# A change to a kernel

A Trainium2 kernel in raw Bass. Each change is traced through the code before it is run; then its result is given, and at the end why.

## The inputs

From the reference program:

~~~python
D_MODEL = 1024
BATCH = 1
SEQ = 256
DEPTH = 2
DEC_BATCH = 8
DEC_SEQ = 8
PAST_LEN = 1024
PAGE_SIZE = 128
N_MIXERS = 2
N_GDN_LAYERS = (DEPTH + 1) // 2
N_NSA_LAYERS = DEPTH // 2
RMS_EPS = 1e-6
GDN_QK_HEADS = 8
GDN_V_HEADS = 16
GDN_DK = 128
GDN_DV = 128
GDN_QK_DIM = GDN_QK_HEADS * GDN_DK
GDN_V_DIM = GDN_V_HEADS * GDN_DV
GDN_CONV_CH = 2 * GDN_QK_DIM + GDN_V_DIM
GDN_CONV_W = 4
GDN_CHUNK = 64
GDN_PROJ = GDN_CONV_CH + GDN_V_DIM + 2 * GDN_V_HEADS
NSA_HEADS = 16
NSA_KV_GROUPS = 4
NSA_GROUP_SIZE = NSA_HEADS // NSA_KV_GROUPS
NSA_DH = 64
NSA_Q_DIM = NSA_HEADS * NSA_DH
NSA_KV_DIM = NSA_KV_GROUPS * NSA_DH
NSA_N_KV = 6
NSA_N_GATES = 3
NSA_PROJ = NSA_Q_DIM + NSA_N_KV * NSA_KV_DIM + NSA_N_GATES * NSA_HEADS
CMP_STRIDE = 16
CMP_LEN = 2 * CMP_STRIDE
CMP_HIDDEN = 256
SEL_BLOCK = 64
SEL_TOPN = 8
WINDOW = 512
NSA_Q_BLOCK = 64
NEG_INF = -1e30
FORCE_SCORE = 1e9
D_FF = 2816
FFN_CONV_W = 3
kernel_name = "hybrid_gdn_nsa_convffn_step"
~~~

The reference program's inputs, by name, type and shape:

~~~text
x_prompt: float32 [1, 256, 1024]
x_sample: float32 [8, 8, 1024]
cache_nsa_kv: float32 [1, 80, 128, 4, 4, 64]
cache_nsa_win: float32 [1, 8, 512, 2, 4, 64]
state_gdn_s: float32 [1, 8, 16, 128, 128]
state_gdn_conv: float32 [1, 8, 3, 4096]
state_ffn_conv: float32 [2, 8, 2, 2816]
page_table: int32 [8, 8]
gdn_norm: float32 [1, 1024]
gdn_w_in: float32 [1, 1024, 6176]
gdn_conv_w: float32 [1, 4, 4096]
gdn_a_log: float32 [1, 16]
gdn_dt_bias: float32 [1, 16]
gdn_out_norm: float32 [1, 128]
gdn_w_out: float32 [1, 2048, 1024]
nsa_norm: float32 [1, 1024]
nsa_w_in: float32 [1, 1024, 2608]
nsa_cmp_pe: float32 [1, 2, 32, 64]
nsa_cmp_w1: float32 [1, 2, 32, 64, 256]
nsa_cmp_w2: float32 [1, 2, 256, 64]
nsa_w_out: float32 [1, 1024, 1024]
ffn_norm: float32 [2, 1024]
ffn_w_up: float32 [2, 1024, 5632]
ffn_conv_w: float32 [2, 3, 2816]
ffn_w_down: float32 [2, 2816, 1024]
final_norm: float32 [1024]
~~~

## The kernel

This version passes the check below. Parts that the changes do not touch are left out, as marked.

~~~python
from contextlib import ExitStack
import numpy as np
import concourse.bass as bass
from concourse import mybir
ALU = mybir.AluOpType
ACT = mybir.ActivationFunctionType
F32 = mybir.dt.float32
F32R = mybir.dt.float32r
I32 = mybir.dt.int32
AX = mybir.AxisListType
P = 128
D = 1024
KD = D // P
TP, NB, TQ = 256, 8, 8
# ... lines 15 to 35 left out
STRIDE, CLEN, CHID = 16, 32, 256
NSUB = PAST // STRIDE
NCMP = NSUB - 1
PSUB = TP // STRIDE
PCMP = PSUB - 1
SELB, TOPN = 64, 8
# ... lines 42 to 61 left out
def constants():
    parts, where, at = [], {}, 0
# ... lines 64 to 116 left out
    for s in range(NB):
        ok = (k[None, :] // TQ == s) & (k[None, :] % TQ <= t[:, None] % TQ)
# ... lines 119 to 135 left out
        self.sem, self.order, self.at, self.first = sem, order, 0, len(order) if lag else 1 if loop else 0
        self.index = {name: n for n, name in enumerate(order)}
        assert len(self.index) == len(order)
    def step(self, name):
        assert self.order[self.at] == name, (name, self.order[self.at])
        self.at = (self.at + 1) % len(self.order)
        return 1
    def count(self, name, it=0):
        return it * len(self.order) + self.index[name] + 1 + self.first
    def all_before(self, it, extra=0):
        return it * len(self.order) + extra + self.first
class Space:
    def __init__(self, low, high, cut, size):
        self.low, self.high, self.cut, self.size, self.at = low, high, cut, size, 0
    def take(self, *dims, parts=P, off=None):
        n = int(np.prod(dims))
        if off is None:
            off = self.at
            self.at += n
        assert off + n <= self.size and (off >= self.cut or off + n <= self.cut), (off, n)
        ap = self.high[0:parts, off - self.cut:off - self.cut + n] if off >= self.cut else self.low[0:parts, off:off + n]
        return shaped(ap, dims)
# ... lines 158 to 164 left out
def build(nc, ins, outs, where, base_cols):
    ctx = ExitStack()
    with ctx:
        def sem(name):
            return ctx.enter_context(nc.semaphore(name))
        def steps(name, order, loop=False, lag=False):
            return Steps(sem(name), order, loop, lag)
# ... lines 172 to 176 left out
        psum = ctx.enter_context(nc.psum_tensor("psum", [P, 8, 512], F32))
        space = Space(sbuf_low, sbuf_high, cut, size)
# ... lines 179 to 188 left out
        ident, ones = const("ident"), const("ones")
# ... lines 190 to 205 left out
        xpg_at = space.at = cut
# ... lines 207 to 241 left out
        space.at = phase
# ... lines 243 to 255 left out
        for half in range(2):
# ... lines 257 to 274 left out
        def pe_start(pe):
# ... lines 276 to 290 left out
            pe.wait_ge(act_steps.sem, act_steps.count("g5"))
            turn(8)
            pe.wait_ge(rows_in, 16 * 7)
            pe.wait_ge(dve_steps.sem, dve_steps.count("g6"))
# ... lines 295 to 297 left out
            pe.wait_ge(act_steps.sem, act_steps.count("g7"))
# ... lines 299 to 310 left out
        def act_start(act):
# ... lines 312 to 320 left out
            for k in range(KD):
                act.wait_ge(dve_steps.sem, dve_steps.count(f"scaled{k}"))
                act.copy(hT_rounded[:, k, :], g_low(k)).then_inc(x_hi, 1)
# ... lines 324 to 328 left out
        def dve_start(dve):
# ... lines 330 to 336 left out
            def add_squares(c):
                sq = hT[:, :, CHUNKS[c]]
                dve.wait_ge(act_steps.sem, act_steps.count(f"square{c}"))
                dve.tensor_tensor(sq[:, 0:4], sq[:, 0:4], sq[:, 4:8], ALU.add).then_inc(dve_steps.sem, dve_steps.step(f"half{c}"))
                dve.wait_ge(dve_steps.sem, dve_steps.count(f"half{c}"))
# ... lines 342 to 355 left out
            dve.wait_ge(dve_steps.sem, dve_steps.count("g6"))
# ... lines 357 to 437 left out
        def stream(sp, name, source, only=None):
# ... lines 439 to 460 left out
        def high_part(act, name, i, j, kn, free=False):
# ... lines 462 to 466 left out
            act.copy(dst[:, 0:kn * P], slot(w)[:, 0:kn * P]).then_inc(hi_done, 1)
# ... lines 468 to 548 left out
        space.at = phase
        qkv = space.take(NCT, T)
        z = space.take(VH, T)
        core = space.at
# ... lines 553 to 585 left out
        def act_gdn_in(act):
# ... lines 587 to 590 left out
            def copy_rows(g):
                act.wait_ge(tails_turned, g + 1)
                act.copy(conv_rows[:, 1024 * g:1024 * g + 1024].rearrange("p (a b) -> p a b", a=2), psum[0:27, 4:6, :]).then_inc(rows_copied, 1)
            act.wait_ge(small_in, 16 * 4)
            act.copy(w_ab_hi, w_ab).then_inc(ab_split, 1)
# ... lines 596 to 613 left out
            for j in range(NCT, 48):
# ... lines 615 to 618 left out
                act.activation(z[:, j - NCT, :], bank("gdn_in", u, l)[:, 0:T], ACT.Silu).then_inc(lane_free[l], 1)
# ... lines 620 to 624 left out
        def pool_gdn_in(pool):
            pool.wait_ge(S1["act"].sem, S1["act"].count("g8"))
# ... lines 627 to 645 left out
        space.at = core
        rows4 = space.take(4, T, parts=VH)
        gtok = space.take(3, 4, VH)
# ... lines 649 to 681 left out
        def dve_gates(dve):
            dve_steps, act_steps = S4["dve"], S4["act"]
            dve.memset(gtok, 0.0).then_inc(dve_steps.sem, dve_steps.step("pad"))
# ... lines 685 to 690 left out
            dve.tensor_scalar(gx[0], gx[0], 1.0, None, ALU.add).then_inc(dve_steps.sem, dve_steps.step("den"))
            dve.wait_ge(dve_steps.sem, dve_steps.count("den"))
# ... lines 693 to 723 left out
            dve.tensor_copy(gtok[:, 0:2], turned[:, 0:2]).then_inc(dve_steps.sem, dve_steps.step("tok"))
            dve.tensor_copy(gtok[TS:P, 2, C_N, :], turned[TS:P, 2, C_N, :])
            dve.tensor_copy(gtok[0:TS, 2], turned[0:TS, 2]).then_inc(dve_steps.sem, dve_steps.step("toks"))
        def pe_gates(pe):
# ... lines 728 to 734 left out
            def spread(j):
                if j >= 4:
                    pe.wait_ge(dve_steps.sem, dve_steps.count(f"out{j - 4}"))
                pe.matmul(psum[:, j % 4, 0:T], ident[0:VH, j:j + 1].to_broadcast([VH, P]), inv_qk, start=True, stop=True).then_inc(
# ... lines 739 to 748 left out
            pe.matmul(psum[TS:P, 5, at:at + VH], gx[1][:, TP:T], ident[0:VH, 0:VH], start=True, stop=True).then_inc(S4["pe"].sem, S4["pe"].step("turned"))
            pe_bias_products(pe)
        space.at = scratch
# ... lines 752 to 778 left out
        both = lambda names: [f"{x}{h}" for x in names for h in range(2)]
# ... lines 780 to 792 left out
        at = idle_at
# ... lines 794 to 797 left out
        TURNED = 3
# ... lines 799 to 880 left out
        def hidden_part(pe, u, v, m, t, half):
            if t == 0 and half == 0:
                pe.wait_ge(C["act"].sem, C["act"].count(f"c{m}", u))
            blocks = turned[m % TURNED].rearrange("p (x n) -> p x n", x=8)[:, :, half:half + NCMP]
# ... lines 885 to 917 left out
        def hidden_silu(act, u, v, t):
            act.wait_ge(C["pe"].sem, C["pe"].count("h0" if t == 0 else "u7", u))
            act.wait_ge(C["pe"].sem, C["pe"].count("o", u - 1))
            act.activation(cmp_hid[t], psum[:, H_BANK[t], 0:4 * NC2], ACT.Silu, bias=pe_bias[:, 2 * v + t:2 * v + t + 1]).then_inc(C["act"].sem, C["act"].step(f"h{t}"))
# ... lines 922 to 943 left out
        def pe_core_pair(pe, i, v):
# ... lines 945 to 975 left out
            for k in range(1, SMALL):
                blocks_of = [(h, c) for h in range(2) for c in range(3 if k < 3 else 2)]
                for name, bank, a, b, ready in (("cp", B_BANK[0], at_c, X_c, "x0" if k == 1 else f"cy{k - 1}"), ("cx", B_BANK[1], Y_c, P_c, f"cp{k}")):
                    pe.wait_ge(dve_steps.sem, dve_steps.count(ready, i))
                    pe.matmul(psum[0:32, bank, 4 * P - 8:4 * P], compact[1 if name == "cp" else 3][:, 0:32], ident[:, 0:8], start=True, stop=True)
                    for h, c in blocks_of:
                        for q in range(4):
                            r = slice(32 * q, 32 * q + 32)
# ... lines 984 to 1017 left out
            for h in range(2):
                pe.wait_ge(act_steps.sem, act_steps.count(f"v{h}", i))
                pe.wait_ge(dve_steps.sem, dve_steps.count(f"p{LEVELS - 1}{h}", i))
                for u in range(3):
                    last = pe.transpose(psum[:, A_BANK[h], u * P:(u + 1) * P], hd[h]["v"][:, u * P:(u + 1) * P], ident)
# ... lines 1023 to 1035 left out
            for h in range(2):
# ... lines 1037 to 1039 left out
                pe.matmul(psum[:, A_BANK[h], 0:P], d["Y"][:, 0:P], d["R"][:, 0, :], start=True, stop=True)
                last = pe.matmul(psum[0:TS, A_BANK[h], P:2 * P], d["Y"][0:TS, TP:T], d["R"][0:TS, 2, :], start=True, stop=True)
# ... lines 1042 to 1052 left out
                pe.matmul(psum[:, B_BANK[h], P:2 * P], kS[:, P:2 * P], d["S"][:, 0, :], start=True, stop=True).then_inc(pe_steps.sem, pe_steps.step(f"ks1{h}"))
            fill(24, 26)
            for h in range(2):
                d = hd[h]
                pe.wait_ge(dve_steps.sem, dve_steps.count(f"r1{h}", i))
                pe.matmul(psum[:, B_BANK[h], 2 * P:3 * P], d["Y"][:, P:2 * P], d["R"][:, 1, :], start=True, stop=True).then_inc(pe_steps.sem, pe_steps.step(f"v1{h}"))
# ... lines 1059 to 1071 left out
            for h in range(2):
# ... lines 1073 to 1076 left out
                for x, b in ((0, A_BANK[h]), (1, B_BANK[h])):
                    r = slice(32 * x, 32 * x + 32)
# ... lines 1079 to 1081 left out
        def act_core(act):
# ... lines 1083 to 1088 left out
            act.copy(bias_rows, psum[:, 6, 0:CHID]).then_inc(bias_act, 1)
            act.wait_ge(bias_pe, 2)
            act.copy(pe_bias, psum[:, 4, 0:4]).then_inc(bias_act, 1)
# ... lines 1092 to 1097 left out
        def take(act, i, x):
            if x == "k":
                return act.copy(kS[:, 0:T], one(qkv[:, bass.ds(QKH + i, 1), :]))
            return act.copy(qS, one(qkv[:, bass.ds(i, 1), :]))
        def act_core_pair(act, g, i, v):
# ... lines 1103 to 1105 left out
            for h in range(2):
                act.copy(hd[h]["v"][:, 0:T], one(qkv[:, bass.ds(2 * QKH + 2 * i + h, 1), :])).then_inc(act_steps.sem, act_steps.step(f"v{h}"))
            act.wait_ge(pe_steps.sem, pe_steps.count("ktok", i))
            act.copy(ktok, psum[:, B_BANK[1], 0:W3].rearrange("p (u c) -> p u c", u=3)).then_inc(act_steps.sem, act_steps.step("ktok"))
# ... lines 1110 to 1119 left out
            for h in range(2):
                for u in range(3):
                    last = act.activation(hd[h]["kdec"][:, u, :], ktok[:, u, :], ACT.Copy, scale=gtok[:, u, C_E, bass.ds(2 * i + h, 1)])
# ... lines 1123 to 1125 left out
            for h in range(2):
                act.wait_ge(pe_steps.sem, pe_steps.count(f"vtok{h}", i))
                for u in range(3):
                    r = P if u < 2 else TS
                    last = act.activation(hd[h]["R"][0:r, u, :], psum[0:r, A_BANK[h], u * P:(u + 1) * P], ACT.Copy,
                                          scale=gtok[0:r, u, C_B, bass.ds(2 * i + h, 1)])
                last.then_inc(act_steps.sem, act_steps.step(f"r{h}"))
            for h in range(2):
                act.wait_ge(pe_steps.sem, pe_steps.count(f"ks{h}", i))
                act.activation(hd[h]["vn"][TS:P, 2, :], psum[TS:P, B_BANK[h], 3 * P:4 * P], ACT.Copy,
                               scale=gtok[TS:P, 2, C_N, bass.ds(2 * i + h, 1)]).then_inc(act_steps.sem, act_steps.step(f"qs{h}"))
            copy_turned_rows(act, i, 6)
            copy_turned_rows(act, i, 7)
            for h in range(2):
                act.wait_ge(pe_steps.sem, pe_steps.count(f"o{h}", i))
                act.copy(one(o_heads[:, bass.ds(2 * i + h, 1), :]), psum[:, A_BANK[h], 0:T]).then_inc(act_steps.sem, act_steps.step(f"o{h}"))
# ... lines 1142 to 1147 left out
        def rows_of(dve, i, h):
            return dve.tensor_scalar(row_src[h], rows4[:, 0:2, :], ident[0:VH, bass.ds(2 * i + h, 1)], None, ALU.mult)
        def dve_core(dve):
# ... lines 1151 to 1159 left out
            for h in hd:
                dve.tensor_copy(h["qkd"][TS:P, TP:T], ident[TS:P, TS:P]).then_inc(pads, 1)
            col = lambda parts, u, c, i, h: gtok[0:parts, u, c, bass.ds(2 * i + h, 1)]
            with dve.Fori(0, QKH) as i:
# ... lines 1164 to 1179 left out
                    dve.tensor_tensor(hd[h]["at"][:, 0:TP], psum[:, GQ_BANK, 0:TP], hd[h]["dec"][:, 0:TP], ALU.mult)
                    dve.tensor_tensor(hd[h]["at"][:, TP:T], psum[:, A_BANK[0], G_COLS], hd[h]["dec"][:, TP:T], ALU.mult).then_inc(dve_steps.sem, dve_steps.step(f"at1{h}"))
                dve.wait_ge(dve_steps.sem, dve_steps.count("at11", i))
                for q in range(4):
                    r = slice(32 * q, 32 * q + 32)
# ... lines 1185 to 1196 left out
                    dve.tensor_tensor(hd[h]["at"][:, 0:T], hd[h]["at"][:, 0:T], hd[h]["bts"][:, 0:T], ALU.mult).then_inc(dve_steps.sem, dve_steps.step(f"at2{h}"))
# ... lines 1198 to 1230 left out
                        dve.tensor_tensor(pair(hd[h]["P"][:, 0:n]), pair(psum[:, A_BANK[h], 0:n]),
                                          const(f"level{k}").unsqueeze(1).to_broadcast([P, 2, P]), ALU.mult).then_inc(dve_steps.sem, dve_steps.step(f"p{k}{h}"))
# ... lines 1233 to 1238 left out
                for h in range(2):
                    dve.wait_ge(pe_steps.sem, pe_steps.count(f"ks{h}", i))
                    dve.wait_ge(act_steps.sem, act_steps.count(f"r{h}", i))
                    dve.scalar_tensor_tensor(out=hd[h]["R"][0:TS, 2, :], in0=psum[0:TS, B_BANK[h], 3 * P:4 * P], scalar=col(TS, 2, C_N, i, h),
                                                    in1=hd[h]["R"][0:TS, 2, :], op0=ALU.mult, op1=ALU.add).then_inc(dve_steps.sem, dve_steps.step(f"rs{h}"))
# ... lines 1244 to 1250 left out
                    dve.tensor_copy(hd[h]["S"][:, 0, :], psum[:, B_BANK[h], 0:P]).then_inc(dve_steps.sem, dve_steps.step(f"s1{h}"))
                for h in range(2):
                    dve.wait_ge(pe_steps.sem, pe_steps.count(f"ks1{h}", i))
                    dve.scalar_tensor_tensor(out=hd[h]["R"][:, 1, :], in0=psum[:, B_BANK[h], P:2 * P], scalar=col(P, 1, C_N, i, h),
                                                    in1=hd[h]["R"][:, 1, :], op0=ALU.mult, op1=ALU.add).then_inc(dve_steps.sem, dve_steps.step(f"r1{h}"))
# ... lines 1256 to 1262 left out
                    dve.scalar_tensor_tensor(out=hd[h]["S"][:, 1, :], in0=hd[h]["S"][:, 0, :], scalar=hd[h]["egc"][:, TP - 1:TP],
                                                    in1=psum[:, B_BANK[h], 3 * P:4 * P], op0=ALU.mult, op1=ALU.add).then_inc(dve_steps.sem, dve_steps.step(f"s2{h}"))
# ... lines 1265 to 1300 left out
        space.at = scratch
# ... lines 1302 to 1304 left out
        S6 = dict(pe=steps("gate_norm_pe", [f"sum{g}" for g in range(8)] + [f"wide{j}" for j in range(VH)]),
                  act=steps("gate_norm_act", [f"sq{g}" for g in range(8)] + ["root"]),
                  dve=steps("gate_norm_dve", [f"gated{g}" for g in range(4)] + ["inv"] + [f"out{j}" for j in range(VH)]))
        o_hi = rounded("gated_high", o_heads)
        o_lo = rounded("gated_low", z)
        def act_gate_norm(act):
# ... lines 1311 to 1318 left out
            for j in range(VH):
                act.wait_ge(S6["dve"].sem, S6["dve"].count(f"out{j}"))
                act.copy(o_hi[:, j, :], z[:, j, :]).then_inc(x_hi, 1)
# ... lines 1322 to 1324 left out
        def pe_gate_norm(pe):
# ... lines 1326 to 1332 left out
            for j in range(VH):
                if j >= 4:
                    pe.wait_ge(S6["dve"].sem, S6["dve"].count(f"out{j - 4}"))
                pe.matmul(psum[:, SPREAD_BANKS[j % 4], 0:T], ident[0:VH, j:j + 1].to_broadcast([VH, P]), inv16, start=True, stop=True).then_inc(
                    S6["pe"].sem, S6["pe"].step(f"wide{j}"))
        def dve_gate_norm(dve):
# ... lines 1339 to 1341 left out
            for g in range(4):
                gate, o = z[:, 4 * g:4 * g + 4, :], o_heads[:, 4 * g:4 * g + 4, :]
                dve.scalar_tensor_tensor(out=gate, in0=o, scalar=out_norm, in1=gate, op0=ALU.mult, op1=ALU.mult).then_inc(
# ... lines 1345 to 1368 left out
        def ffn_stage(l, norm, next_norm):
# ... lines 1370 to 1378 left out
            rows = space.take(FF, parts=18, off=dead)
# ... lines 1380 to 1386 left out
            tap_done = steps(f"ffn{l}_first_tap", [f"tap{u}" for u in range(NFT)])
            silu_done = steps(f"ffn{l}_silu", [f"silu{u}" for u in range(NFT)])
            conv_done = steps(f"ffn{l}_conv", [x for u in range(NFT) for x in conv_steps(f"{u}", FP)])
            product_done = steps(f"ffn{l}_product", [f"product{u}" for u in range(NFT)])
# ... lines 1391 to 1398 left out
            def pe(eng):
                def unit(i, j, from_tile=None):
                    multiply_unit(eng, up, i, j, tile, h_high, lambda k: low_rounded[:, k, :], KD, from_tile=from_tile)
                def turn_tail(i, j, done):
# ... lines 1403 to 1405 left out
                    ins_ = eng.transpose(psum[0:nt, 4, j * P:(j + 1) * P], tails[:, j, 0:nt], ident)
# ... lines 1407 to 1427 left out
            def act(eng):
# ... lines 1429 to 1434 left out
                def hidden_high(u):
                    eng.wait_ge(product_done.sem, product_done.count(f"product{u}"))
                    eng.copy(hidden_hi[:, u, :], hid[:, u, :]).then_inc(x_hi, 1)
                def copy_rows(g, n):
                    eng.wait_ge(tails_turned, g + 1)
                    eng.copy(rows[:, 512 * g:512 * g + n * P], psum[0:nt, 4, 0:n * P]).then_inc(rows_copied, 1)
# ... lines 1441 to 1519 left out
            return dict(pe=pe, act=act, dve=dve, pool=pool, source=source)
        def nsa_stages():
# ... lines 1522 to 1534 left out
            ckT_p = space.take(2, PCMP)
            cv_p = space.take(KV_DIM, parts=PCMP)
# ... lines 1537 to 1551 left out
            out_lo = rounded("o_low", space.take(KD, T, off=att_at))
            w_gate_hi = space.take(KD, 3 * HEADS, off=after_rows_s + KD * T)
            assert after_rows_s + KD * (T + 3 * HEADS) <= hi_at
            w_gate_lo, w_gate_hi = rounded("w_gate_low", w_gate), rounded("w_gate_high", w_gate_hi)
            out_hi = rounded("o_high", space.take(KD, T, off=after_rows_s))
            gate_scaled = sem("gates_scaled")
            gate_done, wg_in, gate_split = sem("gates_product"), sem("gate_columns_in"), sem("gate_columns_split")
            K_SEL, V_SEL, K_WIN, V_WIN = (slice(x * KV_DIM, (x + 1) * KV_DIM) for x in (2, 3, 4, 5))
# ... lines 1560 to 1583 left out
            def act_in(act):
                act.wait_ge(wg_in, 16)
                act.copy(w_gate_hi, w_gate).then_inc(gate_split, 1)
# ... lines 1587 to 1599 left out
                        if l == 0 and n + 2 < 10:
                            low_part(dve, "nsa_in", n + 2, KD * 2)
                dve.wait_ge(gate_done, 1)
                dve.tensor_tensor(gates48, psum[0:48, 6, 0:T], rinv[0:48, :], ALU.mult).then_inc(gate_scaled, 1)
            def load_w1_again(pool, v):
                pool.dma_start(w1_again[v], ins["nsa_cmp_w1"][0, v].rearrange("s d h -> (s d) h").rearrange("(c p) h -> p c h", p=P)).then_inc(w1_again_in[v], 16)
            def pool_in(pool):
                pool.wait_ge(unit_done, UNITS["nsa_in"][0])
                pool.dma_start(w_gate, ins["nsa_w_in"][0].rearrange("(k p) n -> p k n", p=P)[:, :, Q_DIM + NKV * KV_DIM:]).then_inc(wg_in, 16)
                pool.dma_start(att, ins["tables"][:, base_cols:base_cols + n_tab]).then_inc(att_in, 16)
                pool.dma_start(w2, ins["nsa_cmp_w2"][0].rearrange("v (t p) d -> p (v t) d", p=P)).then_inc(att_in, 16)
                load_w1_again(pool, 0)
                pool.wait_ge(gate_split, 1)
                pool.tensor_tensor(w_gate_lo, w_gate, w_gate_hi, ALU.subtract).then_inc(gate_split, 1)
                pool.wait_ge(att_in, 32)
            space.at = work
            rows_at = after_rows_s - NKV * KV_DIM
            assert rows_at + 16 * CHID <= after_rows_s + KD * T
            w1_again = [space.take(16, CHID, off=rows_at), space.take(16, CHID)]
            sub = space.take(2, 8, 4 * PSUB)
            after_sub = space.at
            k_sel = space.take(NPG, KV_DIM)
            k_win = space.take(WIN // P, KV_DIM)
            after_k = space.at
            k_in, kw_in = sem("sample_k_in"), sem("sample_k_window_in")
            kv_rows = ins["cache_nsa_kv"].rearrange("l g s c j d -> (l g) s (c j d)")
            win_rows = ins["cache_nsa_win"].rearrange("l b (t p) c j d -> (l b) p t (c j d)", p=P)
            def load_keys(pool, it, pages_free=None, window_free=None):
                pages = [pool.value_load(pages_sb[0:1, bass.ds(NPG * it + g, 1)], min_val=0, max_val=NPOOL - 1) for g in range(NPG)]
                if pages_free is not None:
                    pages_free()
                for g in range(NPG):
                    src = kv_rows[bass.ds(pages[g], 1)].rearrange("o s c -> (o s) c")
                    pool.dma_start(k_sel[:, g, :], src[:, K_SEL]).then_inc(k_in, 16)
                w = win_rows[bass.ds(it, 1)].rearrange("o p t c -> (o p) t c")
                if window_free is not None:
# ... lines 1636 to 1645 stand in the diff
            def pe_rows(pe):
# ... lines 1647 to 1672 stand in the diff
                    for t in range(2):
                        h0 = 64 * (g % 2)
                        last = pe.matmul(psum[h0:h0 + DH, 0, (g // 2) * PCMP:(g // 2 + 1) * PCMP], w2[:, t, :],
                                         hid_p[:, 0, t * 60 + g * PCMP:t * 60 + (g + 1) * PCMP], start=(t == 0), stop=(t == 1))
                last.then_inc(pe_steps.sem, pe_steps.step("ok"))
                pe.wait_ge(act_steps.sem, act_steps.count("hv"))
                for g in range(4):
                    for t in range(2):
# ... lines 1681 to 1692 stand in the diff
                    for g in range(4):
                        for s2 in range(2):
                            if s2 == (kind == "act"):
                                src = kvT[64 * (g % 2):64 * (g % 2) + DH, 2 * kv + g // 2, 0:TP].rearrange("p (n m s) -> p m n s", m=8, s=2)[:, :, :, s2]
                                dst = sub[64 * s2:64 * s2 + DH, kv, :, g * PSUB:(g + 1) * PSUB]
                                (eng.tensor_copy if kind == "dve" else eng.copy)(dst, src).then_inc(R[kind].sem, R[kind].step(f"sub{n}"))
                                n += 1
            def act_rows(act):
                act_steps, pe_steps = R["act"], R["pe"]
# ... lines 1702 to 1721 stand in the diff
                dve.wait_ge(dve_steps.sem, dve_steps.count("den"))
                dve.reciprocal(gates48, gates48).then_inc(dve_steps.sem, dve_steps.step("gate"))
                for n, (tb, rows, q) in enumerate(groups):
                    if n % 2 == 0:
                        dve.wait_ge(pe_steps.sem, pe_steps.count(f"g{n}"))
                        dve.tensor_copy(rows_dst(tb, rows, q), psum[0:rows, n % 4, :]).then_inc(dve_steps.sem, dve_steps.step(f"g{n}"))
                dve.wait_ge(pe_steps.sem, pe_steps.count("gt"))
                gt = psum[:, 4, 0:3 * 48].rearrange("p (a b) -> p a b", a=3)
                for t in range(2):
                    for h in range(2):
                        dve.tensor_copy(gate_pairs[:, h].rearrange("p (g r t c) -> p g r t c", g=2, r=4, t=2)[:, :, :, t, :],
                                        gt[:, t, :].rearrange("p (g h r c) -> p g h r c", g=2, h=2, r=4)[:, :, h])
                dve.tensor_copy(gate_p[0:TS, 2, :], gt[0:TS, 2, :]).then_inc(dve_steps.sem, dve_steps.step("gtok"))
                dve.wait_ge(dve_steps.sem, dve_steps.count("gtok"))
                dve.tensor_tensor(gate_wide, gate_p[0:TS, 2, :].unsqueeze(1).to_broadcast([TS, NB, 48]),
                                         const("tok_seq", TS).unsqueeze(2).to_broadcast([TS, NB, 48]), ALU.mult).then_inc(dve_steps.sem, dve_steps.step("gwide"))
                dve.wait_ge(pe_steps.sem, pe_steps.count("gw"))
                dve.tensor_tensor(gate_pick, psum[:, 5, 0:NB * 48].rearrange("p (b c) -> p b c", b=NB),
                                         table("own_head").unsqueeze(1).to_broadcast([P, NB, 48]), ALU.mult).then_inc(dve_steps.sem, dve_steps.step("gpick"))
                dve.wait_ge(dve_steps.sem, dve_steps.count("gpick"))
                dve.tensor_reduce(gate_s, gate_pick.rearrange("p b (h c) -> p b c h", c=3), AX.X, ALU.add).then_inc(dve_steps.sem, dve_steps.step("gsum"))
                dve.wait_ge(pe_steps.sem, pe_steps.count("ok"))
                dve.tensor_copy(ckT_p, psum[:, 0, 0:2 * PCMP].rearrange("p (a b) -> p a b", a=2)).then_inc(dve_steps.sem, dve_steps.step("k"))
                dve.wait_ge(pe_steps.sem, pe_steps.count("ov"))
                dve.tensor_copy(cv_p, psum[0:PCMP, 1, 0:KV_DIM]).then_inc(dve_steps.sem, dve_steps.step("v"))
            def pool_rows(pool):
                load_w1_again(pool, 1)
                pool.dma_start(ckT, ck_dram).then_inc(cmp_in, 16)
                pool.dma_start(cv, cv_dram).then_inc(cmp_in, 16)
                pool.wait_ge(R["dve"].sem, R["dve"].count("g8"))
                pool.wait_ge(R["act"].sem, R["act"].count("g7"))
                kvp = outs["kv_rows_prompt"].rearrange("l b (t p) c g d -> p (l b t) (c g d)", p=P)
                wp = outs["win_prompt"].rearrange("l b (t p) c g d -> p (l b t) (c g d)", p=P)
                pool.dma_start(kvp, rows_p[:, :, 0:4 * KV_DIM]).then_inc(stored, 16)
                pool.dma_start(wp, rows_p[:, :, 4 * KV_DIM:]).then_inc(stored, 16)
                pool.dma_start(outs["kv_rows_sample"].rearrange("l b q c g d -> (l b q) (c g d)"), rows_s[:, 0:4 * KV_DIM]).then_inc(stored, 16)
# ... lines 1758 to 1763 left out
            o_tok = space.take(2, 2, Q_DIM // 2, off=ring_at + 2 * SLOT)
            o_parts = space.take(2, 6, DH, off=ring_at + 2 * SLOT + 2 * Q_DIM)
# ... lines 1766 to 1769 left out
            p0, sc_p, mx_p, sm_p, c_p = space.take(2, 2 * P), space.take(2, 2 * PCMP), space.take(2, 6), space.take(2, 6), space.take(2, 6)
# ... lines 1771 to 1776 left out
            kT = space.take(2, PAST, off=dead)
            pT = space.take(12, P, off=dead + 2 * PAST)
            assert dead + 2 * PAST + 12 * P <= base_cols
            kTw = space.take(2, WIN, off=xpg_at)
            q2 = space.take(2, 32, off=xpg_at + 2 * WIN)
            pc = space.take(2, 2 * P, off=xpg_at + 2 * WIN + 64, parts=PCMP)
            assert xpg_at + 2 * WIN + 64 + 4 * P <= xpg_at + 2 * (GP + TP + NB * (GP + TQ)) * 2 + 8 * 27
# ... lines 1784 to 1801 left out
            A = dict(pe=steps("ahead_pe", ["t0", "t1", "cmp", "t2", "pc", "ir", "t3", "is", "t4", "t5"]),
                     act=steps("ahead_act", ["q", "t0", "t1", "ecmp", "t2", "t3", "t4", "t5", "cv"]),
                     dve=steps("ahead_dve", ["scmp", "mcmp", "icmp", "pcmp", "pc", "ir", "is", "gt", "eq", "eqe", "gte", "rank", "pen"]))
            M = dict(pe=steps("mixed_pe", ["sa", "win", "sel", "ptw", "ta", "pts", "ptn", "oa", "sb", "ocmp", "o", "tb", "ob", "ot"], lag=True),
                     act=steps("mixed_act", ["ea", "ewin", "ptw", "esel", "p0", "pc", "pts", "eb", "p1", "q"], lag=True),
                     dve=steps("mixed_dve", ["s00", "s01", "sc0", "sc1", "m0", "mc", "swin", "swn", "mwin", "ssel", "ssn", "spen", "msel", "pv",
                                             "inva", "ca", "ptn", "mula", "reda", "s10", "s11", "m1", "inv", "c", "invb", "cb", "mul", "red",
                                             "mulb", "redb", "oT0", "oT1"], lag=True))
            AO = dict(pe=steps("prompt_out_pe", [f"g{n}" for n in range(4)]),
                      dve=steps("prompt_out_dve", ["g0", "g2"]), act=steps("prompt_out_act", ["g1", "g3"]))
# ... lines 1812 to 1816 left out
            def stream_mixed(sp):
# ... lines 1818 to 1846 left out
                sp.wait_ge(AO["pe"].sem, AO["pe"].count("g3"))
# ... lines 1848 to 1860 left out
            def pe_turn_keys(pe, n, it, first=False):
# ... lines 1862 to 1868 left out
                for j in range(4):
                    src = k_sel[:, 4 * (n % 2) + j, :] if n < 4 else k_win[:, j, :]
                    gp = n // 2 if n < 4 else n - 4
                    last = pe.transpose(psum[:, b, j * P:(j + 1) * P], src[:, gp * P:(gp + 1) * P], ident)
                last.then_inc(A["pe"].sem, A["pe"].step(f"t{n}"))
            def act_turn_keys(act, n, it, first=False):
                act.wait_ge(A["pe"].sem, A["pe"].count(f"t{n}", it))
                dst = kT[:, n // 2, 512 * (n % 2):512 * (n % 2 + 1)] if n < 4 else kTw[:, n - 4, :]
                act.copy(dst, psum[:, FIRST_BANKS[n] if first else T_BANK_K, :]).then_inc(A["act"].sem, A["act"].step(f"t{n}"))
            def pe_compressed_scores(pe, it):
                for g in range(GROUPS):
                    lo = slice(64 * (g % 2), 64 * (g % 2) + DH)
                    last = pe.matmul(psum[32 * g:32 * g + 32, Y_BANK, 0:NCMP], q2[lo, g // 2, :], ck_now[lo, g // 2, :], start=True, stop=True)
                last.then_inc(A["pe"].sem, A["pe"].step("cmp"))
            def pe_turn_compressed(pe, it):
                pe.wait_ge(A["dve"].sem, A["dve"].count("pcmp", it))
                pe.transpose(psum[:, Z_BANK, 0:P], sc_wide, ident).then_inc(A["pe"].sem, A["pe"].step("pc"))
# ... lines 1886 to 1911 left out
            def pe_mixed_part(pe, i, gp, last=False):
                ps, ds, as_ = M["pe"], M["dve"], M["act"]
                it = i + 1
                rows_of = [slice(64 * h, 64 * h + DH) for h in range(2)]
                head_cols = lambda x, h: slice(x.start + (2 * gp + h) * DH, x.start + (2 * gp + h + 1) * DH)
                group_rows = [slice(32 * g, 32 * g + 32) for g in range(GROUPS)]
# ... lines 1918 to 1921 left out
                def sequence_outputs(c0, pieces):
                    for n, (p_of, v_of) in enumerate(pieces):
                        for g in range(GROUPS):
                            done = pe.matmul(psum[group_rows[g], X_BANK[2], c0:c0 + DH], p_of(group_rows[g]), v_of(slice(g * DH, (g + 1) * DH)),
# ... lines 1926 to 1932 left out
                for t in range(2):
                    for h in range(2):
# ... lines 1935 to 1937 left out
                        done = pe.matmul(psum[:, P_BANK[h], 256 + 16 * t:256 + 16 * t + PCMP], qs[rows_of[h], t * P:(t + 1) * P], ckT_p[rows_of[h], gp, :], start=True, stop=True)
# ... lines 1939 to 1951 left out
                for j in range(4):
                    done = pe.transpose(psum[:, X_BANK[2], j * P:(j + 1) * P], sw[:, j * P:(j + 1) * P], ident)
# ... lines 1954 to 1956 left out
                for h in range(2):
                    b = psum[:, P_BANK[h], :]
                    for x in range(2):
                        pe.transpose(b[:, x * P:(x + 1) * P], s0[:, h, x, :], ident)
                        done = pe.transpose(b[0:PCMP, (2 + x) * P:(3 + x) * P], sc_p[:, h, x * PCMP:(x + 1) * PCMP], ident)
# ... lines 1962 to 1964 left out
                for j in range(8):
                    done = pe.transpose(psum[:, X_BANK[j // 4], (j % 4) * P:(j % 4 + 1) * P], ss[:, j * P:(j + 1) * P], ident)
                done.then_inc(ps.sem, ps.step("pts"))
                pe.transpose(psum[0:TS, Z_BANK, 0:P], ss[:, PAST:], ident)
                pe.transpose(psum[0:TS, Z_BANK, P:2 * P], sw[:, WIN:], ident).then_inc(ps.sem, ps.step("ptn"))
# ... lines 1970 to 1998 left out
                for h in range(2):
                    for x in range(2):
                        for y in range(2):
                            done = pe.transpose(psum[:, P_BANK[h], (2 * x + y) * P:(2 * x + y + 1) * P], s1[:, h, x, y * P:(y + 1) * P], ident)
# ... lines 2003 to 2018 left out
                pe.transpose(psum[:, Z_BANK, 0:P], o_wide, ident).then_inc(ps.sem, ps.step("ot"))
            def act_take_q(act, it):
                act.copy(ck_now, ckT[:, :, bass.ds(NCMP * it, NCMP)])
                done = act.copy(q2.rearrange("p a (r q) -> p (a r) q", r=4), qT[:, :, bass.ds(TP + TQ * it, TQ)])
                done.then_inc(A["act"].sem, A["act"].step("q"))
            def act_take_values(act, it):
                act.copy(cv_now, one(cv[:, bass.ds(it, 1), :])).then_inc(A["act"].sem, A["act"].step("cv"))
# ... lines 2026 to 2044 left out
            def act_take_pair(act, it):
                return act.copy(qs, one(qT[:, bass.ds(it, 1), 0:TP]))
            def act_mixed_part(act, i, last=False):
# ... lines 2048 to 2052 left out
                for h in range(2):
                    for x in range(2):
                        exponent(s0[:, h, x, :], h, 1 + x)
                        done = exponent(sc_p[:, h, x * PCMP:(x + 1) * PCMP], h, 3 * x)
# ... lines 2057 to 2065 left out
                act.copy(pT[:, 8:12, :], psum[:, X_BANK[2], :].rearrange("p (a b) -> p a b", a=4)).then_inc(as_.sem, as_.step("ptw"))
# ... lines 2067 to 2069 left out
                act.copy(p0, psum[:, P_BANK[0]:P_BANK[1] + 1, 0:2 * P]).then_inc(as_.sem, as_.step("p0"))
                act.copy(pc, psum[0:PCMP, P_BANK[0]:P_BANK[1] + 1, 2 * P:4 * P]).then_inc(as_.sem, as_.step("pc"))
# ... lines 2072 to 2074 left out
                act.copy(pT[:, 0:8, :].rearrange("p (y a) b -> p y (a b)", y=2), psum[:, X_BANK[0]:X_BANK[1] + 1, :]).then_inc(as_.sem, as_.step("pts"))
# ... lines 2076 to 2085 left out
                act.copy(p1, psum[:, P_BANK[0]:P_BANK[1] + 1, :]).then_inc(as_.sem, as_.step("p1"))
# ... lines 2087 to 2108 left out
            def dve_rank(dve, it):
                a = A["dve"]
                dve.wait_ge(a.sem, a.count("is", it))
                other = imp.unsqueeze(1).to_broadcast([P, n14, n14])
                this = imp.unsqueeze(2).to_broadcast([P, n14, n14])
                dve.tensor_tensor(cmpg, other, this, ALU.is_gt).then_inc(a.sem, a.step("gt"))
                dve.tensor_tensor(cmpe, other, this, ALU.is_equal).then_inc(a.sem, a.step("eq"))
                dve.wait_ge(a.sem, a.count("eq", it))
                dve.tensor_tensor(cmpe, cmpe, table("earlier", n14), ALU.mult).then_inc(a.sem, a.step("eqe"))
# ... lines 2118 to 2139 left out
            def dve_mixed_part(dve, i, gp, last=False):
# ... lines 2141 to 2149 left out
                for h in range(2):
                    dve.scalar_tensor_tensor(out=sc_p[:, h].rearrange("p (a b) -> p a b", a=2), in0=table("cdist", 2), scalar=slopes[h],
                                             in1=psum[:, P_BANK[h], 256:288].rearrange("p (a b) -> p a b", a=2)[:, :, 0:PCMP], op0=ALU.mult, op1=ALU.add).then_inc(ds.sem, ds.step(f"sc{h}"))
# ... lines 2153 to 2167 left out
                blocks = ss[:, SELB:SELB * (1 + n14)].rearrange("p (a b) -> p a b", a=n14)
                dve.tensor_tensor(blocks, blocks, pen.unsqueeze(2).to_broadcast([P, n14, SELB]), ALU.add).then_inc(ds.sem, ds.step("spen"))
# ... lines 2170 to 2172 left out
                dve.tensor_tensor(sc_p, sc_p, table("cvalid").unsqueeze(1).to_broadcast([P, 2, 2 * PCMP]), ALU.mult).then_inc(ds.sem, ds.step("pv"))
# ... lines 2174 to 2197 left out
                gate = one(gate_s[:, bass.ds(i, 1), :])
                dve.tensor_copy(cc[:, 0:1], gate[:, 0:1])
                dve.tensor_tensor(cc[:, 1:3], sm[:, 1:3], gate[:, 1:3], ALU.mult).then_inc(ds.sem, ds.step("c"))
# ... lines 2201 to 2229 left out
            out_blocks = [(tb, half) for tb in range(2) for half in range(2)]
            def pe_prompt_out(pe):
                pe.wait_ge(M["dve"].sem, M["dve"].count("redb", LAST))
                for n, (tb, half) in enumerate(out_blocks):
                    for j in range(4):
                        g, r2 = 2 * half + j // 2, j % 2
                        c0 = (4 * (g // 2) + 2 * r2) * DH
                        last = pe.transpose(psum[:, n, j * P:(j + 1) * P], o_tok[:, tb, g % 2, c0:c0 + P], ident)
                    last.then_inc(AO["pe"].sem, AO["pe"].step(f"g{n}"))
            def prompt_out(eng, kind):
                for n, (tb, half) in enumerate(out_blocks):
                    if n % 2 == (kind == "act"):
                        eng.wait_ge(AO["pe"].sem, AO["pe"].count(f"g{n}"))
                        (eng.tensor_copy if kind == "dve" else eng.copy)(
                            hT[:, 4 * half:4 * half + 4, tb * P:(tb + 1) * P], psum[:, n, :].rearrange("p (a b) -> p a b", a=4)).then_inc(AO[kind].sem, AO[kind].step(f"g{n}"))
            def act_out(act):
                high_part(act, "nsa_out", 0, 0, KD * 2)
                for k in range(KD):
                    act.copy(out_hi[:, k, :], hT[:, k, :]).then_inc(x_hi, 1)
# ... lines 2249 to 2280 left out
            return dict(stream_in=stream_in,
# ... lines 2282 to 2286 left out
        def final_stage():
# ... lines 2288 to 2291 left out
            y_rows = [slice(0, P), slice(P, TP), slice(T - P, T)]
            inv_rows = conv_y[0][:, 0:3]
            s = dict(pe=steps("y_turned", [f"x{k}" for k in range(KD - 1)] + ["sums", f"x{KD - 1}"]),
                     dve=steps("y_copied_dve", ["inverse", "g1", "g3", "g5"]), act=steps("y_copied_act", ["root", "g0", "g2", "g4"]))
            def pe_turn(pe, k):
                pe.wait_ge(x_hi, SPLITS["final"][0] + k + 1)
                for tb in range(3):
                    last = pe.transpose(psum[:, Y_BANK[2 * tb + k // 4], (k % 4) * P:(k % 4 + 1) * P], hT[:, k, y_rows[tb]], ident)
# ... lines 2300 to 2306 left out
            def copy(eng, kind):
                for n in range(6):
                    if n % 2 == (kind == "dve"):
                        dst, src = y[:, n // 2, 512 * (n % 2):512 * (n % 2) + 512], psum[:, Y_BANK[n], :]
                        scale = inv_rows[:, n // 2:n // 2 + 1]
                        ins_ = eng.tensor_scalar(dst, src, scale, None, ALU.mult) if kind == "dve" else eng.activation(dst, src, ACT.Copy, scale=scale)
                        ins_.then_inc(s[kind].sem, s[kind].step(f"g{n}"))
            def act(eng):
# ... lines 2315 to 2318 left out
                copy(eng, "act")
            def dve(eng):
# ... lines 2321 to 2324 left out
                copy(eng, "dve")
# ... lines 2326 to 2336 left out
            return dict(pe=pe, pe_turn=pe_turn, act=act, dve=dve, pool=pool)
# ... lines 2338 to 2349 left out
        xw_low = space.take(KD, T, off=phase)
# ... lines 2351 to 2545 left out
~~~

## The check

Each version is built for the chip and then run in the instruction-level simulator with its race detector on. The run must end, and the outputs must be finite and agree with the reference within bounds. A version can fail by a data race, a semaphore race, a deadlock, NaN or inf, wrong values, a read of memory that it has not written, or a refusal by the build. The simulator fills memory that was never written with NaN and refuses most reads of bytes that still belong to an earlier tile.

## Change 1, to the kernel above

~~~diff
--- before.py
+++ after.py
@@ -1636,10 +1636,11 @@
                     window_free()
                 pool.dma_start(k_win, w[:, :, 0:KV_DIM]).then_inc(kw_in, 16)
             hid_p = space.take(2, 2 * 4 * PCMP, off=xpg_at)
+            z_rows = space.take(2, CHID, off=xpg_at + 2 * 2 * 4 * PCMP)
             groups = [(tb, rows, q) for tb, rows in ((0, P), (1, P), (2, TS)) for q in range(3)]
-            R = dict(pe=steps("rows_pe", ["hk"] + [f"g{n}" for n in range(9)] + ["gt", "gw", "hv", "ok", "ov"]),
-                     dve=steps("rows_dve", [f"sub{n}" for n in range(8)] + ["den", "gate", "g0", "g2", "g4", "g6", "g8", "gtok", "gwide", "gpick", "gsum", "k", "v"]),
-                     act=steps("rows_act", [f"sub{n}" for n in range(8)] + ["gexp", "hk", "g1", "g3", "g5", "g7", "hv"]))
+            R = dict(pe=steps("rows_pe", ["zk"] + [f"g{n}" for n in range(9)] + ["hk", "gt", "gw", "zv", "hv", "ok", "ov"]),
+                     dve=steps("rows_dve", ["zero"] + [f"sub{n}" for n in range(8)] + ["den", "gate", "g0", "g2", "g4", "g6", "g8", "gtok", "gwide", "gpick", "gsum", "k", "v"]),
+                     act=steps("rows_act", [f"sub{n}" for n in range(8)] + ["gexp", "zk", "g1", "g3", "g5", "g7", "hk", "zv", "hv"]))
             same_q = table("same_q")
             def rows_dst(tb, rows, q):
                 return (rows_p[:, tb, 512 * q:512 * (q + 1)] if tb < 2 else rows_s[:, 512 * q:512 * (q + 1)])
@@ -1647,26 +1648,37 @@
                 pe_steps, dve_steps, act_steps = R["pe"], R["dve"], R["act"]
                 def hidden_rows(kv, name):
                     pe.wait_ge(w1_again_in[kv], 16)
+                    for m in range(8):
+                        for half in range(2):
+                            last = pe.matmul(psum[64 * half:64 * half + 64 - half, 6 + kv, 0:CHID], sub[:, kv, m, half:4 * PSUB],
+                                             w1_again[kv][:, 8 * half + m, :], start=(m == 0), stop=(m == 7))
+                    last.then_inc(pe_steps.sem, pe_steps.step(name))
+                def hidden_columns(kv, rows_name, name):
+                    pe.wait_ge(act_steps.sem, act_steps.count(rows_name))
                     for t in range(2):
-                        blocks = lambda m, half: sub[:, kv, m, :].rearrange("p (x n) -> p x n", x=4)[:, :, half:half + PCMP]
-                        last = hidden_products_again(pe, kv, t, psum[:, 6 + kv, t * 60:(t + 1) * 60], blocks)
+                        for half in range(2):
+                            pick = ident[:, 64 * half:64 * half + 64].rearrange("p (x n) -> p x n", x=4)[:, :, 0:PCMP]
+                            last = pe.matmul(psum[:, 6 + kv, CHID + t * 60:CHID + (t + 1) * 60], z_rows[:, kv, t * P:(t + 1) * P], pick,
+                                             start=(half == 0), stop=(half == 1))
                     last.then_inc(pe_steps.sem, pe_steps.step(name))
                 pe.wait_ge(dve_steps.sem, dve_steps.count("sub7"))
                 pe.wait_ge(act_steps.sem, act_steps.count("sub7"))
-                hidden_rows(0, "hk")
+                hidden_rows(0, "zk")
                 for n, (tb, rows, q) in enumerate(groups):
                     if n >= 4:
                         pe.wait_ge((dve_steps if n % 2 == 0 else act_steps).sem, (dve_steps if n % 2 == 0 else act_steps).count(f"g{n - 4}"))
                     for j in range(4):
                         last = pe.transpose(psum[0:rows, n % 4, j * P:(j + 1) * P], kvT[:, 4 * q + j, tb * P:tb * P + rows], ident)
                     last.then_inc(pe_steps.sem, pe_steps.step(f"g{n}"))
+                hidden_columns(0, "zk", "hk")
                 pe.wait_ge(dve_steps.sem, dve_steps.count("gate"))
                 for tb, rows in ((0, P), (1, P), (2, TS)):
                     last = pe.transpose(psum[0:rows, 4, tb * 48:(tb + 1) * 48], gates48[:, tb * P:tb * P + rows], ident[0:48, 0:48])
                 last.then_inc(pe_steps.sem, pe_steps.step("gt"))
                 pe.wait_ge(dve_steps.sem, dve_steps.count("gwide"))
                 pe.matmul(psum[:, 5, 0:NB * 48], same_q[0:TS, :], gate_wide.rearrange("p b c -> p (b c)"), start=True, stop=True).then_inc(pe_steps.sem, pe_steps.step("gw"))
-                hidden_rows(1, "hv")
+                hidden_rows(1, "zv")
+                hidden_columns(1, "zv", "hv")
                 pe.wait_ge(act_steps.sem, act_steps.count("g7"))
                 pe.wait_ge(act_steps.sem, act_steps.count("hk"))
                 for g in range(4):
@@ -1681,12 +1693,6 @@
                         last = pe.matmul(psum[0:PCMP, 1, g * DH:(g + 1) * DH], hid_p[:, 1, t * 60 + g * PCMP:t * 60 + (g + 1) * PCMP],
                                          w2[:, 2 + t, :], start=(t == 0), stop=(t == 1))
                 last.then_inc(pe_steps.sem, pe_steps.step("ov"))
-            def hidden_products_again(pe, v, t, out, rhs):
-                for half in range(2):
-                    for m in range(8):
-                        last = pe.matmul(out, w1_again[v][:, 8 * half + m, t * P:(t + 1) * P], rhs(m, half),
-                                         start=(half == 0 and m == 0), stop=(half == 1 and m == 7))
-                return last
             def sub_copies(eng, kind):
                 n = 0
                 for kv in range(2):
@@ -1702,20 +1708,30 @@
                 def silu_rows(kv, name):
                     act.wait_ge(pe_steps.sem, pe_steps.count(name))
                     for t in range(2):
-                        last = act.activation(hid_p[:, kv, t * 60:(t + 1) * 60], psum[:, 6 + kv, t * 60:(t + 1) * 60], ACT.Silu,
+                        last = act.activation(hid_p[:, kv, t * 60:(t + 1) * 60], psum[:, 6 + kv, CHID + t * 60:CHID + (t + 1) * 60], ACT.Silu,
                                               bias=pe_bias[:, 2 * kv + t:2 * kv + t + 1])
+                    last.then_inc(act_steps.sem, act_steps.step(name))
+                def copy_hidden_rows(kv, name):
+                    act.wait_ge(R["dve"].sem, R["dve"].count("zero"))
+                    act.wait_ge(pe_steps.sem, pe_steps.count(name))
+                    for half in range(2):
+                        r = slice(64 * half, 64 * half + 64 - half)
+                        last = act.copy(z_rows[r, kv, :], psum[r, 6 + kv, 0:CHID])
                     last.then_inc(act_steps.sem, act_steps.step(name))
                 sub_copies(act, "act")
                 act.wait_ge(gate_scaled, 1)
                 act.activation(gates48, gates48, ACT.Exp, scale=-1.0).then_inc(act_steps.sem, act_steps.step("gexp"))
-                silu_rows(0, "hk")
+                copy_hidden_rows(0, "zk")
                 for n, (tb, rows, q) in enumerate(groups):
                     if n % 2:
                         act.wait_ge(pe_steps.sem, pe_steps.count(f"g{n}"))
                         act.copy(rows_dst(tb, rows, q), psum[0:rows, n % 4, :]).then_inc(act_steps.sem, act_steps.step(f"g{n}"))
+                silu_rows(0, "hk")
+                copy_hidden_rows(1, "zv")
                 silu_rows(1, "hv")
             def dve_rows(dve):
                 dve_steps, pe_steps, act_steps = R["dve"], R["pe"], R["act"]
+                dve.memset(z_rows[64:P], 0.0).then_inc(dve_steps.sem, dve_steps.step("zero"))
                 sub_copies(dve, "dve")
                 dve.wait_ge(act_steps.sem, act_steps.count("gexp"))
                 dve.tensor_scalar(gates48, gates48, 1.0, None, ALU.add).then_inc(dve_steps.sem, dve_steps.step("den"))
~~~

### Trace

1. Hunks in order.
 - Hunk 1 adds `z_rows` (2 x 256 floats at `xpg_at + 240`) and re-lists the step names of `R`: `zk`, `zv`, `zero`, with `hk` moved.
 - Hunk 2, PE: `hidden_rows` now writes token rows into banks 6 and 7, columns 0:256; the new `hidden_columns` turns them into columns 256:376. `hk` moves after the nine group transposes.
 - Hunk 3 deletes `hidden_products_again`.
 - Hunk 4, ScalarE: `silu_rows` reads from column `CHID` on, and `copy_hidden_rows` is new. VectorE: a memset of `z_rows[64:P]` is new.

2. Shapes of the row products. PSUB = 256/16 = 16 and PCMP = 15, so `sub[:, kv, m, half:4 * PSUB]` has 64 columns for half 0 and 63 for half 1. The outputs are `64 * half:64 * half + 64 - half`, that is 0:64 and 64:127, so M matches. N is 256 fp32 = 1 KiB, inside a bank. The output starts at partition 0 or 64, both legal column tiles, and K is 128.

3. Meaning. The old product for block (x, n) used sub column 16x+n+half with weight `8 * half + m`. Now half 0 row i holds column i, and half 1 row 64+i holds column i+1. The largest needed i is 48+14 = 62, row 126, the last one written. In `hidden_columns`, `pick` takes ident columns 64*half + 16x + n with n<15, so out[c, 15x+n] = z[16x+n, c] + z[64+16x+n, c]. That is the old sum over both halves. For t=0 the hidden channels are 0:128, for t=1 128:256, as before. The order 15x+n is what `hid_p[..., t * 60 + g * PCMP...]` reads. Values agree.

4. Do the interleaved groups spoil each other's accumulation? The m loop is outer: m=0 half 0 starts on quadrants 0-1, m=0 half 1 starts on quadrants 2-3, then m=1..7 add. The Trainium skill's PSUM page says `first_mm` clears the bank only over the written quadrants, and that groups in different quadrants are independent. 63 columns round up to 64, so half 1 stays in quadrants 2-3. Closed. Different column tiles may also write one bank at once.

5. In `hidden_columns`, t=0 does half 0 (start), half 1 (stop); t=1 then starts again in the same bank. The second start clears bits, not data, and the t=0 group is already complete. Columns 256:316 and 316:376 are below 512. The row data in 0:256 was read beforehand, because PE waits `act_steps.count(rows_name)`.

6. Row 127: PE reads all 128 rows of `z_rows`, and 0 times NaN would be NaN. Who writes row 127? `dve.memset(z_rows[64:P], 0.0)` covers partitions 64 to 127 for both kv. ScalarE then overwrites 64:127 after `act.wait_ge(R["dve"].sem, ...count("zero"))`, so that write pair is ordered. PE has also waited for dve `sub7`, which follows `zero` on the same semaphore. Rows 0:64 come from the half 0 copy. PSUM row 127, never written by the row product, is not copied. Closed.

7. ScalarE copies: half 0 then half 1, with the increment on the last one. The queue is strict FIFO and the increment belongs to the second copy; the two write disjoint rows. PE waits for that increment before reading. Both copies start at partitions 0 and 64, with 64 and 63 rows, fp32 PSUM to SBUF, legal for ScalarE.

8. Step orders, checked against the assert in `step`.
 - PE code: zk, g0..g8, hk, gt, gw, zv, hv, ok, ov; the list is equal.
 - ScalarE code: sub0..sub7, gexp, zk, g1, g3, g5, g7, hk, zv, hv; equal.
 - VectorE: zero, sub0..sub7, den, gate and the rest; equal.
 - Counts go by name: dve `sub7` is now 9, act `sub7` still 8, act `zk` 10, act `hk` 15.

9. Deadlock? PE `zk` needs both `sub7` and the weights. ScalarE `gexp` needs `gate_scaled`, given in the previous stage; ScalarE `zk` needs PE `zk` and dve `zero`. PE g4 needs the VectorE copy of g0, behind `gate`, behind `gexp`. PE g5 needs ScalarE g1, behind `zk`, whose PE product is already issued. PE g8 needs VectorE g4. PE `hk` needs only ScalarE `zk`. VectorE then reaches `gwide` after PE `gt`; PE does `gw` and `zv`. ScalarE goes g7, `hk` silu (PE `hk` done), copy after PE `zv`; PE `hv` follows. The waits on `g7`, `hk` and later `hv` all have producers ahead of them. No cycle.

10. Banks. Bank 6 was read by VectorE for `gates48`; that read precedes `sub7` on VectorE, so PE's first write is ordered. Afterwards bank 6 goes PE zk, ScalarE copy, PE hk, ScalarE silu, each with a wait. Bank 7 goes PE zv, ScalarE copy, PE hv, silu. The transposes between use banks 0-3, the gates banks 4 and 5. No collision.

11. Does the move disturb `w1_again[0]`? It begins at `after_rows_s - NKV * KV_DIM`, which suggests it lies over `rows_s`, written by the copies of g6, g7 and g8; being 16 x 256 floats long, it also runs on over what follows, so copies of earlier groups may write there too. Its only PE reader is now `zk`, still issued before g0. The skill says matmuls complete in program order, so a wait on PE g0 or on any later group covers those reads. `hidden_columns` reads only `z_rows` and ident. Closed.

12. Where does `z_rows` lie? `hid_p` takes 2*120 = 240 floats at `xpg_at`; `2 * 2 * 4 * PCMP` = 240, so `z_rows` covers 240 to 752, with no overlap. Later owner: `kTw`, 1024 floats at `xpg_at`, written by ScalarE after PE `t4`. The printed A step order and names put that after the rows stage; the last `z_rows` reader, PE `hv`, precedes `ov`, the last `hid_p` reader, so whatever guards `hid_p` guards `z_rows`. `q2` and `pc` start at +1024, beyond.

13. Earlier owner: the memset has no wait of its own. It follows `dve.wait_ge(gate_done, 1)` on VectorE at the end of the previous stage, and that product comes after the convolution stage's results passed through PE. So the padded convolution buffers there appear finished. The placements of lines 1522 to 1551 are left out; whether a short-lived buffer such as `gate_wide` sits at +240 cannot be told from the print.

14. Remaining operands: `z_rows` and ident are used as `hid_p` and ident were in fp32; `pick` is [P, 4, 15] against 60 output columns, the shape the old `blocks` had against the same 60-wide output. The deleted helper has no printed caller left.

15. Weighing: algebra, counts, banks and the zero row all close. The riskiest access is PE's full 128-row read of `z_rows`, closed by the `zero` memset ahead of `sub7`. The remaining doubt is an unprinted neighbour at `xpg_at + 240`. The forecast is a pass.

Verdict before the run: it passes the check (chance of passing: 85 in 100).

### Result

The version passed the check. It also gave the right result on a Trainium2 chip.

## Why change 1 passed

A near version failed with a data race:

~~~text
PsumBankConflict: PSUM bank conflict (core 0): PE WRITE(psum) and the earlier PE WRITE(psum) both use PSUM bank 6, partitions 0-31, and nothing orders them: the earlier instruction is PE instruction #6716 and engine PE is only synchronized with PE instructions through #6699. PSUM collision: two Tensor Engine matmuls from different row tiles (stationary operands at SBUF partitions 0 and 64, tiling mode 64x128) write the same PSUM bank quadrant (partitions 0-127 and 0-127) without ordering. The PE array runs different row tiles of one tiling mode concurrently; on trn2 this is NRT error 1004 (PSUM_COLLISION) at 4 or more fp32 columns per matmul and silently wrong sums at 1-2 columns.
[cut]
~~~

From that version to this one:

~~~diff
--- before.py
+++ after.py
@@ -1640,5 +1640,5 @@
             groups = [(tb, rows, q) for tb, rows in ((0, P), (1, P), (2, TS)) for q in range(3)]
             R = dict(pe=steps("rows_pe", ["zk"] + [f"g{n}" for n in range(9)] + ["hk", "gt", "gw", "zv", "hv", "ok", "ov"]),
-                     dve=steps("rows_dve", [f"sub{n}" for n in range(8)] + ["den", "gate", "g0", "g2", "g4", "g6", "g8", "gtok", "gwide", "gpick", "gsum", "k", "v"]),
+                     dve=steps("rows_dve", ["zero"] + [f"sub{n}" for n in range(8)] + ["den", "gate", "g0", "g2", "g4", "g6", "g8", "gtok", "gwide", "gpick", "gsum", "k", "v"]),
                      act=steps("rows_act", [f"sub{n}" for n in range(8)] + ["gexp", "zk", "g1", "g3", "g5", "g7", "hk", "zv", "hv"]))
             same_q = table("same_q")
@@ -1658,7 +1658,6 @@
                     for t in range(2):
                         for half in range(2):
-                            r = slice(64 * half, 64 * half + 64 - half)
-                            pick = ident[r, 64 * half:64 * half + 64].rearrange("p (x n) -> p x n", x=4)[:, :, 0:PCMP]
-                            last = pe.matmul(psum[:, 6 + kv, CHID + t * 60:CHID + (t + 1) * 60], z_rows[r, kv, t * P:(t + 1) * P], pick,
+                            pick = ident[:, 64 * half:64 * half + 64].rearrange("p (x n) -> p x n", x=4)[:, :, 0:PCMP]
+                            last = pe.matmul(psum[:, 6 + kv, CHID + t * 60:CHID + (t + 1) * 60], z_rows[:, kv, t * P:(t + 1) * P], pick,
                                              start=(half == 0), stop=(half == 1))
                     last.then_inc(pe_steps.sem, pe_steps.step(name))
@@ -1714,4 +1713,5 @@
                     last.then_inc(act_steps.sem, act_steps.step(name))
                 def copy_hidden_rows(kv, name):
+                    act.wait_ge(R["dve"].sem, R["dve"].count("zero"))
                     act.wait_ge(pe_steps.sem, pe_steps.count(name))
                     for half in range(2):
@@ -1732,4 +1732,5 @@
             def dve_rows(dve):
                 dve_steps, pe_steps, act_steps = R["dve"], R["pe"], R["act"]
+                dve.memset(z_rows[64:P], 0.0).then_inc(dve_steps.sem, dve_steps.step("zero"))
                 sub_copies(dve, "dve")
                 dve.wait_ge(act_steps.sem, act_steps.count("gexp"))
~~~

The weak place is the pair of matmuls per `t` in `hidden_columns`. Both write `psum[:, 6 + kv, CHID + t * 60:CHID + (t + 1) * 60]`, 60 columns, with no wait between them.

The near version sliced the operands with `r = slice(64 * half, 64 * half + 64 - half)`, so the stationary `z_rows[r, ...]` started at partition 0, then 64. Its message names two matmuls from those row tiles in bank 6 (`kv` 0), tiling mode 64x128. The PSUM page gives the same rule: different row tiles may not access one bank at the same time, and software must order them.

This version passes `z_rows[:, kv, t * P:(t + 1) * P]` and `ident[:, 64 * half:64 * half + 64]`. Both matmuls contract all 128 partitions, so no second row tile exists. The identity's zeros drop the other half's rows, and the sum is unchanged.

The price is that row 127, which no copy writes (the second copy covers 64 to 126), is now read. `dve.memset(z_rows[64:P], 0.0)` fills it, so zero is not multiplied by NaN. The `zero` wait orders that memset before the ScalarE copy into rows 64 to 126. Dropping the memset or that wait was not run. The near version was not run on a chip.

The trace in hindsight. The forecast was right, but the trace passed over the main risk: no step asks about row tiles in `hidden_columns`. Step 4 covers only the bits and column tiles of the row products, and step 5 only the bits, the columns and the wait for the row copy. Step 6 is sound and decides the row 127 question: memset, `zero`, and `sub7` at count 9.

Step 12 is false in "`q2` and `pc` start at +1024": `q2` starts at +1024, `pc` at +1024+64 = +1088. Both still lie beyond 752. Step 13 calls all of lines 1522 to 1551 left out, but lines 1535 and 1536 (`ckT_p` and `cv_p`) are printed.

Steps 11, 12 and 13 rested partly on left-out lines: where `rows_s` lies, the order into the later stage, and earlier owners of the bytes at `xpg_at + 240`. The pass shows that no fault was met there in the simulator; the chip result was right too.

To carry over. When one accumulation is split into matmuls over partition slices, check where each stationary operand starts: starts at 0 and 64 are different row tiles, and in one tiling mode they must not write the same PSUM bank quadrant unordered. If the slices are widened to all 128 rows against a zero-padded selector, check that every added row is written first.
